# A change to a kernel

A Trainium2 kernel in Tile. Each change is traced through the code before it is run; then its result is given, and at the end why.

## The inputs

From the reference program:

~~~python
D_MODEL = 1024
BATCH = 1
SEQ = 512
DEPTH = 1
RET_HEADS = D_MODEL // 256
RET_QK_DIM = D_MODEL
RET_V_DIM = 2 * D_MODEL
RET_HEAD_QK = RET_QK_DIM // RET_HEADS
RET_HEAD_V = RET_V_DIM // RET_HEADS
RET_CHUNK = 128
ROPE_BASE = 10000.0
GN_EPS = 1e-5
CONV_DIM = D_MODEL
CONV_WIDTH = 31
LN_EPS = 1e-5
RMS_EPS = 1e-6
IN_SPLITS = (RET_QK_DIM, RET_QK_DIM, RET_V_DIM, RET_V_DIM, CONV_DIM, CONV_DIM, CONV_DIM, D_MODEL, D_MODEL)
IN_WIDTH = sum(IN_SPLITS)
MEM_LEN = 256
EPS = 1e-6
HEAD_DIM = 64
ATTN_WIDTH = D_MODEL // 2
ATTN_Q_HEADS = ATTN_WIDTH // HEAD_DIM
ATTN_KV_HEADS = 2
ATTN_REP = ATTN_Q_HEADS // ATTN_KV_HEADS
KV_WIDTH = ATTN_KV_HEADS * HEAD_DIM
WINDOW = 128
ATTN_BLOCK = 128
SGU_WIDTH = D_MODEL - ATTN_WIDTH
SGU_GROUP_DIM = 64
SGU_GROUPS = SGU_WIDTH // SGU_GROUP_DIM
SGU_CHUNK = 128
IN_WIDTH_2 = ATTN_WIDTH + 2 * KV_WIDTH + 2 * SGU_WIDTH
X_HEADS = 4
X_HEAD_DIM = D_MODEL // X_HEADS
N_GROUPS = 4
EXPERTS_PER_GROUP = 8
TOP_K = 2
MOE_BLOCK = 256
def setup_inputs(seed=0):
    out = dict(first_inputs(seed))
    for name, value in second_inputs(seed + 1).items():
        if name != "x":
            out[name + "_2"] = value
    return out
def setup_inputs(seed=0):
    import zlib
    import numpy as np
    out = dict(_drawn_inputs(seed))
    spreads = {}
    factors = {'conv_b': 4.25,
     'conv_ln_g': 4.19,
     'conv_ln_b': 8.0,
     'post_norm_g': 3.744,
     'q_norm_2': 2.953,
     'attn_sinks_2': 4.419,
     'sgu_norm_2': 4.14,
     'out_norm_sgu_2': 2.86,
     'norm_cross_2': 6.414,
     'norm_mem_2': 5.247,
     'cq_norm_2': 5.503,
     'ck_norm_2': 5.935,
     'norm_ffn_2': 8.0}
    for name, (base, spread) in spreads.items():
        noise = np.random.default_rng([zlib.crc32(name.encode()), seed]).standard_normal(out[name].shape)
        drawn = base * np.exp(spread * noise) if base else spread * noise
        out[name] = __import__('jax').numpy.asarray(drawn.astype(out[name].dtype))
    for name, factor in factors.items():
        out[name] = (out[name] * factor).astype(out[name].dtype)
    return out
~~~

## The kernel

This version passes the check below. Parts that the changes do not touch are left out, as marked.

~~~python
import math
from collections import deque
from contextlib import ExitStack
import numpy as np
import concourse.bass as bass
import concourse.tile as tile
from concourse import mybir
F32 = mybir.dt.float32
F32R = mybir.dt.float32r
I32 = mybir.dt.int32
BF16 = mybir.dt.bfloat16
U32 = mybir.dt.uint32
# ... lines 13 to 17 left out
T, D = 512, 1024
KT = D // 128
# ... lines 20 to 62 left out
def layouts(inp):
    d = {}
    d["ident"] = np.eye(128, dtype=np.float32)
# ... lines 66 to 68 left out
    d["sgwt"] = np.ascontiguousarray(np.asarray(inp["sgu_w_2"]).transpose(2, 0, 1))
    d["sgbt"] = np.ascontiguousarray(np.asarray(inp["sgu_b_2"]).T)
    d["rows"] = np.concatenate([np.asarray(inp[n]).reshape(-1) for n in R_SPEC])[None]
    d["gffn"] = np.ascontiguousarray(
        np.asarray(inp["norm_ffn_2"]).reshape(2, 128, 4).transpose(0, 2, 1).reshape(1, D))
    d["onorm"] = np.concatenate([np.asarray(inp["out_norm_attn_2"]), np.asarray(inp["out_norm_sgu_2"])])[None]
    d["wr"] = np.ascontiguousarray(np.concatenate(
        [np.asarray(inp["w_router_group_2"]), np.zeros((D, 4), np.float32)] + list(np.asarray(inp["w_router_expert_2"])), 1)
# ... lines 77 to 87 left out
def build(tc, I, out):
    nc = tc.nc
    V, A, G, PE = nc.vector, nc.scalar, nc.gpsimd, nc.tensor
    es = ExitStack()
    def pool(name, **kw):
        return tc.tile_pool(name=name, bufs=kw.pop("bufs", 1), reuse_waits="tile", **kw)
# ... lines 94 to 110 left out
    def mm(o, l, r, start, stop):
        PE.matmul(o, l, r, start=start, stop=stop)
    def mm3(o, ah, al, bh, bl, start, stop):
        mm(o, al, bh, start, False)
        mm(o, ah, bl, False, False)
        mm(o, ah, bh, False, stop)
# ... lines 117 to 124 left out
    def wload(parts, k0, nk=4):
        r = raws.next()
        c = 0
        for ap in parts:
# ... lines 129 to 138 left out
    def chunks(parts, kt):
        for k0 in range(0, kt, 4):
            r, n = wload(parts, k0)
            for s in range(2):
                yield k0 + 2 * s, *wsplit(r[:, 2 * s:2 * s + 2, :n], n, lo_engine[0]), n
    def proj_b(parts, xh, xl, kt, nbg=0, nbanks=4, between=()):
        b = [ps() for _ in range(nbanks)]
        between = dict(between)
        for k0, wh, wl, n in chunks(parts, kt):
# ... lines 148 to 156 left out
    def proj_a(parts, xh, xl, kt, nbg=0, tiles=NT):
        b = [ps() for _ in range(tiles)]
        for k0, wh, wl, n in chunks(parts, kt):
# ... lines 160 to 167 left out
    ident = cp.tile([128, 128], F32, name="ident")
    nc.scalar.dma_start(ident, I["ident"])
# ... lines 170 to 173 left out
    def rstd(o, ss, n, eps):
        V.tensor_scalar(o, ss, 1.0 / n, eps, OP.mult, OP.add)
        w = o.shape[1]
        G.tensor_tensor(o, o, mhalf[:, :w], op=OP.pow)
    def transpose(o, i):
        PE.transpose(o, i, ident[:i.shape[0], :i.shape[0]])
# ... lines 180 to 187 left out
    xscr = dp.tile([T, D], F32, name="xscr")
# ... lines 189 to 191 left out
    memt = zp.tile([128, 2, D], F32, name="memt")
    for m in range(2):
        nc.sync.dma_start(memt[:, m, :], I["mem_2"][0, m * 128:(m + 1) * 128, :])
    vec = cp.tile([128, V_N], F32, name="vec")
    nc.scalar.dma_start(vec, I["vec"])
# ... lines 197 to 199 left out
    junk = zp.tile([128, D], F32, name="junk")
# ... lines 201 to 219 left out
    def mem_scales():
        for m in range(2):
            A.activation(junk, memt[:, m, :], AF.Square, accum_out=ssm[:, m:m + 1])
        rstd(rsm, ssm, D, 1e-6)
        V.tensor_mul(rsm2, rsm, rsm)
    xt = zp.tile([128, NT, D], F32, name="xt")
    def x_load(m):
        nc.sync.dma_start(xt[:, m, :], I["x"][0, m * 128:(m + 1) * 128, :])
# ... lines 228 to 230 left out
    def ada_load(j, q):
        r = zp.tile([128, 4, 512], F32, name="adar", bufs=3)
        for i in range(2):
            c = i * D + j * 256
            nc.sync.dma_start(r[:, :, i * 256:i * 256 + 256],
                              I["w_ada"][0, q * 512:q * 512 + 512, c:c + 256].rearrange("(k p) n -> p k n", p=128))
# ... lines 237 to 242 left out
    def features(j):
        macc = zp.tile([128, 512], F32, name="macc", bufs=2)
        for q in range(2):
            if (j, q) not in adar:
                ada_next(1)
            r = adar.pop((j, q))
# ... lines 249 to 255 left out
        for i in range(4):
            mm(mo[:, i:i + 1], macc[:, i * 128:i * 128 + 128], onesf[:, :1], True, True)
# ... lines 258 to 277 left out
    def mem_proj(w):
# ... lines 279 to 291 left out
        for k0 in range(0, KT, 2):
            if k0 % 4 == 0:
                r = load(k0)
            if tb:
                mem_features(k0 // 2, tb.pop(0))
# ... lines 297 to 303 left out
    def key_norm(bk):
# ... lines 305 to 311 left out
        V.tensor_mul(by_tile(ss), by_tile(ss), rsm2.unsqueeze(2).to_broadcast([128, 2, 2]))
        rstd(rs, ss, 256, 1e-6)
        V.tensor_mul(by_tile(rs), by_tile(rs), rsm.unsqueeze(2).to_broadcast([128, 2, 2]))
        kns = []
        for m in range(2):
            kn = zp.tile([128, 2, 256], F32, name="kn", bufs=2)
            V.tensor_mul(kn, bk[m].rearrange("p (h d) -> p h d", h=2),
                         rs[:, 2 * m:2 * m + 2].unsqueeze(2).to_broadcast([128, 2, 256]))
            kns.append(kn)
        return kns
    def key_store(nb, kns):
# ... lines 323 to 332 left out
        G.dma_start(kscr[:, nb * 1024:nb * 1024 + 1024], kS.rearrange("p a b c -> p (a b c)"))
    def value_store(nb, bv):
        for m in range(2):
            vS = zp.tile([128, 512], F32, name="vS", bufs=2)
            A.activation(vS, bv[m], AF.Copy, scale=rsm[:, m:m + 1])
            G.dma_start(vscr[:, m * D + nb * 512:m * D + nb * 512 + 512], vS)
    ck, cv_ = I["w_ck_2"], I["w_cv_2"]
    EN = mybir.EngineType
    with tc.manual_schedule(engines={EN.PE, EN.DVE, EN.Activation}):
        bk = mem_proj(ck[:, :512])
        G.dma_start(cst, I["cst"])
# ... lines 344 to 352 left out
    rstd(rsx, ssx, D, 1e-6)
# ... lines 354 to 358 left out
    W = I["w_in"][0]
# ... lines 360 to 364 left out
    nc.sync.dma_start(pos, I["positions"].to_broadcast([128, T]))
# ... lines 366 to 379 left out
    nc.sync.dma_start(cw, I["cwt"])
# ... lines 381 to 388 left out
    def conv_half(hf):
# ... lines 390 to 394 left out
        for m in range(4):
# ... lines 396 to 399 left out
            st = {}
            def tap(j, k=k, ap=ap, st=st):
                if j == 0:
                    st["o"] = rp.tile([128, T], F32, name="cvo", bufs=2)
                    V.tensor_scalar(st["o"], ap[:, 0:T], cw[:, k, 0:1], vcol("conv_b", k), OP.mult, OP.add)
                else:
                    V.scalar_tensor_tensor(st["o"], ap[:, j:j + T], cw[:, k, j:j + 1], st["o"], op0=OP.mult, op1=OP.add)
                if j == 30:
                    if k == 0:
                        V.tensor_copy(csum, st["o"])
                    else:
                        V.tensor_add(csum, csum, st["o"])
                    G.dma_start(ascr[:, k, :], st["o"])
# ... lines 413 to 426 left out
    def ret_out(h, yH, yL, nbg):
        for nb in range(2):
            b = proj_b([I["w_ret_out"][0, h * 512:(h + 1) * 512, nb * 512:nb * 512 + 512]], yH, yL, 4, nbg)
# ... lines 430 to 438 left out
    for h in range(4):
        dec = rp.tile([128, T], F32, name="dec", bufs=1)
        G.dma_start(dec, I["dec"][h])
# ... lines 442 to 490 left out
        for it in range(NT):
# ... lines 492 to 495 left out
            st = sp.tile([128, 6], F32, name="bnst")
            V.bn_stats(st, b)
            mv = sp.tile([128, 2], F32, name="bnmv")
            V.bn_aggr(mv, st)
# ... lines 500 to 534 left out
    sgb = xp.tile([128, KT, T], F32, name="sgb")
    def gate_b(nb):
        b = proj_b(col(10240, nb), hH, hL, KT, 1)
        for m in range(4):
            A.activation(sgb[:, nb * 4 + m, :], b[m], AF.Sigmoid)
    gacc = xp.tile([128, D], F32, name="gacc")
    def ada_gate(k2):
        r = xp.tile([128, 2, D], F32, name="adg")
        G.dma_start(r, I["w_ada"][0, k2 * 256:k2 * 256 + 256, 2048:].rearrange("(k p) n -> p k n", p=128))
# ... lines 544 to 551 left out
    def gate_col():
        b = ps()
        for j in range(8):
            mm(b[:, j:j + 1], gacc[:, j * 128:j * 128 + 128], onesf[:, :1], True, True)
# ... lines 556 to 558 left out
    mm(mups, onesf, csum, True, True)
    gate_b(0)
    mu = xp.tile([128, T], F32, name="mu")
    V.tensor_scalar(mu, mups, 1.0 / D, None, OP.mult)
# ... lines 563 to 572 left out
    for m in range(NT):
        mm(b[:, m:m + 1], sqs[:, m * 128:m * 128 + 128], onesf[:, :1], True, True)
    rsl = sp.tile([128, 4], F32, name="rsl")
    rstd(rsl, b[:, :4], D, 1e-5)
    gate_b(1)
    b = ps()
    for m in range(NT):
        mm(b[:, m * 128:m * 128 + 128], rsl[:, m:m + 1].to_broadcast([128, 128]), ident, True, True)
# ... lines 581 to 597 left out
    for nb in range(2):
        b = proj_b([I["w_conv_out"][0, :, nb * 512:nb * 512 + 512]], cH, cL, KT)
        for m in range(4):
            k = nb * 4 + m
            V.tensor_mul(sgb[:, k, :], b[m], sgb[:, k, :])
            V.tensor_add(sgb[:, k, :], sgb[:, k, :], ya[:, k, :])
            split(gH[:, k, :], gL[:, k, :], sgb[:, k, :])
# ... lines 605 to 617 left out
    def alt(n, shape=(128, D)):
        two[n] += 1
        return lp.tile(list(shape), F32, name=f"{n}{two[n] % 2}")
    def gain(ap):
        g = alt("gain")
        G.dma_start(g, ap.to_broadcast([128, D]))
        return g
    def block(parts, kt=KT):
        return list(chunks(parts, kt))
    def tile_mm(ws, xh, xl, o):
        n = ws[0][3]
        kt = 2 * len(ws)
        for k0, wh, wl, _ in ws:
# ... lines 631 to 644 left out
    def norm_tile(x, g):
# ... lines 646 to 649 left out
        rstd(rs, ss, D, 1e-6)
        V.scalar_tensor_tensor(xs, x, rs, g, op0=OP.mult, op1=OP.mult)
        return xs
    gb = alt("gain")
    for nb in range(2):
        b = ps()
        for j in range(4):
            mm(b[:, j * 128:j * 128 + 128], gcol[:, nb * 4 + j:nb * 4 + j + 1].to_broadcast([128, 128]), ident, True, True)
        A.copy(gb[:, nb * 512:nb * 512 + 512], b)
    xr = [lp.tile([128, D], F32, name=f"xr{m}") for m in range(NT)]
    ssy = sp.tile([128, NT, 2], F32, name="ssy", bufs=1)
    g_mix = gain(I["norm_mix_2"].unsqueeze(0))
    xn, xT = [], []
    for nb in range(2):
        ws = block([I["w_out"][0, :, nb * 512:nb * 512 + 512]])
        s = slice(nb * 512, nb * 512 + 512)
        for m in range(NT):
            b = ps()
            tile_mm(ws, lambda k: gH[:, k, m * 128:m * 128 + 128], lambda k: gL[:, k, m * 128:m * 128 + 128], b)
            if nb == 1 and m > 1:
                xT.append(xtile(xn[m - 2]))
            A.copy(xr[m][:, s], b)
            A.activation(jk, b, AF.Square, accum_out=ssy[:, m, nb:nb + 1])
            if nb == 1:
                xi = lp.tile([128, D], F32, name=f"X{4 - m % 3}")
                G.dma_start(xi, I["x"][0, m * 128:(m + 1) * 128, :])
                s1 = sp.tile([128, 1], F32, name="ss1")
                V.tensor_add(s1, ssy[:, m, 0:1], ssy[:, m, 1:2])
                rs = sp.tile([128, 1], F32, name="rs1")
                rstd(rs, s1, D, 1e-6)
                V.scalar_tensor_tensor(xr[m], xr[m], rs, gb, op0=OP.mult, op1=OP.mult)
                V.tensor_add(xr[m], xr[m], xi)
                xn.append(norm_tile(xr[m], g_mix))
    p1.close()
    p5 = ExitStack()
    ap_ = p5.enter_context(pool("att"))
    pps.close()
    pps2 = ExitStack()
    pq = pps2.enter_context(pool("psum2", space=PSUM))
    def pmm():
        return pq.tile([128, 512], F32, name="pmm", bufs=3)
    def psc():
        return pq.tile([128, 512], F32, name="psc", bufs=2)
    def ptr():
        return pq.tile([128, 512], F32, name="ptr", bufs=2)
    def ppv():
        return pq.tile([128, 512], F32, name="ppv", bufs=1)
    psx[0] = ptr
    rows = ap_.tile([128, 904], F32, name="rows")
# ... lines 699 to 707 stand in the diff
    def bc(ap, n):
        return ap.unsqueeze(2).to_broadcast([128, ap.shape[1], n])
    W2 = I["w_in_2"]
    kT = ap_.tile([128, 2, 2, NT, 128], F32R, name="kT")
    vS = ap_.tile([128, NT, 128], F32, name="vS")
    r = raws.next().rearrange("p k n -> p (k n)").rearrange("p (k n) -> p k n", k=8)
    nc.sync.dma_start(r, W2[:, 512:768].rearrange("(k p) n -> p k n", p=128))
    wkv = []
    for s in range(2):
        w = [t.rearrange("p (k n) -> p k n", k=4) for t in wsp.next()]
        split(w[0], w[1], r[:, 4 * s:4 * s + 4, :], V)
        wkv.append(w)
    ws = block([W2[:, :512]])
    def xk(m):
        return (lambda k: xT[m][:, 0, k, :]), (lambda k: xT[m][:, 1, k, :])
    def head_norm(b, nh, g, o, perm):
        A.activation(jk[:, :nh * 64], b, AF.Square)
        ss = sp.tile([128, 8], F32, name="ss8")[:, :nh]
        V.tensor_reduce(ss, jk[:, :nh * 64].rearrange("p (h d) -> p h d", h=nh), AX.X, OP.add)
        rs = sp.tile([128, 8], F32, name="rs8")[:, :nh]
        rstd(rs, ss, 64, 1e-6)
        V.tensor_mul(o, b.rearrange("p (h d) -> p h d", h=nh), bc(rs, 64))
        V.tensor_mul(o, o, g[:, None, :].to_broadcast([128, nh, 64]))
    qb = []
    def kv_tile(m):
        b = psc() if m < 2 else pmm()
        for k in range(KT):
            w = wkv[k // 4]
            mm3(b[:, :256], xT[m][:, 0, k, :], xT[m][:, 1, k, :], w[0][:, k % 4], w[1][:, k % 4], k == 0, k == KT - 1)
        kn = ap_.tile([128, 2, 64], F32, name="kn", bufs=3)
        head_norm(b[:, :128], 2, kg, kn, False)
        A.copy(vS[:, m, :], b[:, 128:256])
        return kn
    def kv_keys(m, kn):
        bt = ptr()
        transpose(bt[:, :128], kn.rearrange("p h d -> p (h d)"))
        for s in range(2):
# ... lines 745 to 750 left out
    def q_mm(m):
        b = pmm()
        tile_mm(ws, *xk(m), b)
        return b
    def attend(m, b):
# ... lines 756 to 769 left out
        mask = cst[:, None, C_BAND + 256 - w:C_BAND + 256].to_broadcast([128, 2, w])
# ... lines 771 to 787 left out
        for j in range(4):
# ... lines 789 to 793 left out
                    transpose(bt[:, (s * nbk + q) * 128:(s * nbk + q) * 128 + 128], P[:, j, s, q * 128:q * 128 + 128])
            PT = ap_.tile([128, 512], F32, name="PT", bufs=1)
            if j % 2:
                V.tensor_copy(PT[:, :2 * w], bt[:, :2 * w])
            else:
                A.copy(PT[:, :2 * w], bt[:, :2 * w])
            for s in range(2):
                for q in range(nbk):
                    mm(bo[:, (s * 4 + j) * 64:(s * 4 + j) * 64 + 64],
                       PT[:, (s * nbk + q) * 128:(s * nbk + q) * 128 + 128],
                       vS[:, m0 + q, s * 64:s * 64 + 64], q == 0, q == nbk - 1)
        V.tensor_add(sm, sm, es_)
        V.reciprocal(sm, sm)
        t = ap_.tile([128, 8, 64], F32, name=f"at{m}")
        smh = sp.tile([128, 2, 4], F32, name="smh")
        V.tensor_copy(smh, sm.rearrange("p j s -> p s j"))
        V.tensor_mul(t, bo.rearrange("p (h d) -> p h d", h=8), bc(smh.rearrange("p s j -> p (s j)"), 64))
        at.append(t.rearrange("p h d -> p (h d)"))
    kns, qs = [], []
    def products(m):
        kns.append(kv_tile(m))
        qs.append(q_mm(m))
    products(0)
    products(1)
    for m in range(NT):
        if m < 2:
            xT.append(xtile(xn[m + 2]))
        kv_keys(m, kns[m])
        attend(m, qs[m])
        if m < 2:
            products(m + 2)
    ws = block([W2[:, 768:1280]])
    us = []
    for m in range(NT):
        b = pmm()
        tile_mm(ws, *xk(m), b)
        u = ap_.tile([128, 512], F32, name=f"u{m}")
        A.activation(u, b, AF.Gelu_apprx_tanh)
# ... lines 832 to 838 stand in the diff
        tile_mm(ws, *xk(m), b)
        vg = ap_.tile([128, 512], F32, name="qn")
        A.activation(vg, b, AF.Gelu_apprx_tanh)
        ss = sp.tile([128, 1], F32, name="ss1")
        A.activation(jk, vg, AF.Square, accum_out=ss)
        rs = sp.tile([128, 1], F32, name="rs1")
        rstd(rs, ss, 512, 1e-6)
        V.scalar_tensor_tensor(vg, vg, rs, sgn, op0=OP.mult, op1=OP.mult)
        bo = ppv()
        for g in range(8):
            mm(bo[:, g * 64:g * 64 + 64], sgw[:, g, :], vg[:, g * 64:g * 64 + 64], True, True)
        sg = ap_.tile([128, 8, 64], F32, name="qj")
        V.tensor_add(sg, bo.rearrange("p (g d) -> p g d", g=8), bc(sgb, 64))
        sg = sg.rearrange("p g d -> p (g d)")
        V.tensor_mul(sg, sg, us[m])
        ss = sp.tile([128, 2], F32, name="ss2")
        A.activation(jk, at[m], AF.Square, accum_out=ss[:, 0:1])
        A.activation(jk, sg, AF.Square, accum_out=ss[:, 1:2])
        rs = sp.tile([128, 2], F32, name="rs2")
        rstd(rs, ss, 512, 1e-6)
        xs = alt("xs")
        V.scalar_tensor_tensor(xs[:, :512], at[m], rs[:, 0:1], g_out[:, :512], op0=OP.mult, op1=OP.mult)
        V.scalar_tensor_tensor(xs[:, 512:], sg, rs[:, 1:2], g_out[:, 512:], op0=OP.mult, op1=OP.mult)
        mT.append(xtile(xs))
    def out_proj(w, xTs, nb, before=None, after=None):
        s = slice(nb * 512, nb * 512 + 512)
        ws = block([w[:, s]])
        for m in range(NT):
            b = pmm()
            tile_mm(ws, lambda k: xTs(m, 0, k), lambda k: xTs(m, 1, k), b)
            if before:
                before(m)
            V.tensor_add(xr[m][:, s], b, xr[m][:, s])
            if after:
                after(m)
    xn, xT = [], []
    g_crs = gain(I["norm_cross_2"].unsqueeze(0))
    mTs = lambda m, l, k: mT[m][:, l, k, :]
    out_proj(I["w_out_2"], mTs, 0)
    out_proj(I["w_out_2"], mTs, 1, lambda m: xT.append(xtile(xn[m - 2])) if m > 1 else None,
             lambda m: xn.append(norm_tile(xr[m], g_crs)))
    p5.close()
    p5 = ExitStack()
    ap_ = p5.enter_context(pool("crs"))
    p6 = ExitStack()
    op_ = p6.enter_context(pool("ot", side="right"))
    kT = ap_.tile([128, 4, 2, 256], F32, name="kT")
    nc.sync.dma_start(kT.rearrange("p h d m -> p (h d m)"), kscr)
# ... lines 887 to 893 stand in the diff
        for m in range(NT):
            b = pmm()
            tile_mm(ws, *xk(m), b)
            if nb == 0 and m < 2:
                xT.append(xtile(xn[m + 2]))
            ss = sp.tile([128, 2], F32, name="ss2")
            for h in range(2):
                A.activation(jk[:, :256], b[:, h * 256:h * 256 + 256], AF.Square, accum_out=ss[:, h:h + 1])
            rs = sp.tile([128, 2], F32, name="rs2")
            rstd(rs, ss, 256, 1e-6)
            qn = ap_.tile([128, 512], F32, name="qn", bufs=2)
            for h in range(2):
                s = slice(h * 256, h * 256 + 256)
                V.scalar_tensor_tensor(qn[:, s], b[:, s], rs[:, h:h + 1], cqg, op0=OP.mult, op1=OP.mult)
            bt = ptr()
            for j in range(4):
                transpose(bt[:, j * 128:j * 128 + 128], qn[:, j * 128:j * 128 + 128])
            qT = ap_.tile([128, 4, 128], F32, name="qT", bufs=2)
            A.copy(qT.rearrange("p j t -> p (j t)"), bt)
            bs = psc()
            for h in range(2):
                for dt in range(2):
                    mm(bs[:, h * 256:h * 256 + 256], qT[:, 2 * h + dt, :], kT[:, 2 * nb + h, dt, :], dt == 0, dt == 1)
            nm = sp.tile([128, 2], F32, name="nm2")
            V.tensor_reduce(nm, bs.rearrange("p (h t) -> p h t", h=2), AX.X, OP.max)
            V.tensor_scalar(nm, nm, -0.0625, None, OP.mult)
            P = ap_.tile([128, 2, 256], F32, name="P", bufs=2)
            sm = sp.tile([128, 2], F32, name="sm2")
            for h in range(2):
                A.activation(P[:, h], bs[:, h * 256:h * 256 + 256], AF.Exp, bias=nm[:, h:h + 1], scale=0.0625,
                             accum_out=sm[:, h:h + 1])
            V.reciprocal(sm, sm)
            for h in range(2):
                V.tensor_scalar(P[:, h], P[:, h], sm[:, h:h + 1], None, OP.mult)
            bt = ptr()
            for h in range(2):
                for q in range(2):
                    transpose(bt[:, (h * 2 + q) * 128:(h * 2 + q) * 128 + 128], P[:, h, q * 128:q * 128 + 128])
            PT = ap_.tile([128, 512], F32, name="PT", bufs=2)
            V.tensor_copy(PT, bt)
            bo = ppv()
            for h in range(2):
                for dt in range(2):
                    c = slice((2 * h + dt) * 128, (2 * h + dt) * 128 + 128)
                    f0 = (2 * nb + h) * 256 + dt * 128
                    for q in range(2):
                        mm(bo[:, c], vS[:, q, f0:f0 + 128], PT[:, (h * 2 + q) * 128:(h * 2 + q) * 128 + 128],
                           q == 0, q == 1)
            bb = bo.rearrange("p (k t) -> p k t", k=4)
            if nb == 0:
                o = op_.tile([128, 2, 4, 128], F32R, name=f"oT{m}")
            else:
                o = xslot([128, 2, 4, 128])
            oT.append(o)
            A.copy(o[:, 0], bb)
            V.tensor_sub(o[:, 1], bb, o[:, 0].bitcast(F32))
    p5.close()
    mp = es.enter_context(pool("moe"))
    pre = es.enter_context(pool("pre"))
    trib = mp.tile([128, 256], BF16, name="trib")
# ... lines 954 to 960 stand in the diff
    hm = []
    def mt_(name, *shape, dtype=F32):
        return mp.tile([128, *shape], dtype, name=name)
    def bcm(ap, n):
        return ap[:, None, :].to_broadcast([128, NT, n])
    lg = mt_("lg", NT, 40)
    v8 = mt_("v8", NT, 8)
    i8 = mt_("i8", NT, 8, dtype=U32)
    gi = mt_("gi", NT, 3)
    el = mt_("el", NT, 32)
    w8 = mt_("w8", NT, 8)
    j8 = mt_("j8", NT, 8, dtype=U32)
    o2 = mt_("o2", NT, 32)
    Mb = mt_("Mb", NT, 32, dtype=BF16)
    pre_ = mt_("pre", NT, 32, dtype=BF16)
    pm1 = mt_("pm1", NT, 32)
# ... lines 977 to 983 stand in the diff
    rb = []
    NE = 4
    iota64 = cst[:, None, C_IOTA:C_IOTA + 64].to_broadcast([128, NE, 64])
    def one_hot(o, m, places, E=V):
        ne = places.shape[1]
        E.tensor_tensor(o[:, m, :ne], iota64[:, :ne], bc(places, 64), OP.is_equal)
    def r_norm(m):
        x = xr[m]
        nc.scalar.dma_start(out[m * 128:m * 128 + 128, :], x)
        xs = alt("xs")
        ss = sp.tile([128, 1], F32, name="ss1")
        A.activation(xs, x, AF.Square, accum_out=ss)
        rt[m].update(xs=xs, ss=ss)
    def r_transpose(m):
        x = xr[m]
        h32 = mp.tile([128, KT, 128], F32, name="OH", bufs=2)
        for hf in range(2):
            b = ptr()
            for j in range(4):
                k = hf * 4 + j
                transpose(b[:, j * 128:j * 128 + 128], x[:, k * 128:k * 128 + 128])
            bb = b.rearrange("p (k t) -> p k t", k=4)
            A.copy(h32[:, hf * 4:hf * 4 + 4, :], bb)
        rt[m].update(h32=h32)
    def r_rstd(m):
        rt[m]["rs"] = sp.tile([128, 1], F32, name="rs1")
        rstd(rt[m]["rs"], rt[m]["ss"], D, 1e-6)
    def by_feature(ap):
        return ap.rearrange("t (c p k) -> t c k p", c=2, k=4)
    def tiles(ap):
        return ap.rearrange("t (c k p) -> t c k p", c=2, k=4)
    def r_scale(m):
        A.activation(tiles(rt[m]["xs"]), by_feature(xr[m]), AF.Copy, scale=rt[m]["rs"])
    def r_gain(m):
        V.tensor_mul(rt[m]["xs"], rt[m]["xs"], g_ffn)
        nc.scalar.dma_start(xscr[m * 128:m * 128 + 128, :], rt[m]["xs"])
    def r_high(m):
        h = xslot([128, 2, D])
# ... lines 1022 to 1025 left out
    def r_logits(m):
        b = rb[0][:, m * 40:m * 40 + 40]
        for k in range(KT):
            mm(b, rt[m]["h32"][:, k, :], wr[:, k, :], k == 0, k == KT - 1)
        rt[m].update(b=b)
    def r_choice(m):
# ... lines 1032 to 1045 left out
        elif m < NT - 1:
            V.tensor_add(pre_[:, m], pre_[:, m - 1], Mb[:, m])
    def r_place(m):
        b = rb[0][:, 160 + m * 32:192 + m * 32]
        if m:
            mm(b, trib[:, 128:], pre_[:, m - 1], True, False)
        mm(b, trib[:, :128], Mb[:, m], m == 0, True)
# ... lines 1053 to 1057 left out
    out_proj(I["w_co_2"], oTs, 0)
    ws = block([I["w_co_2"][:, 512:]])
# ... lines 1060 to 1067 left out
    for e in range(33):
        w1 = [("w1", e, c) for c in range(4)] if e < 32 else []
        w3 = [("w3", e, c) for c in range(4)] if e < 32 else []
        w2 = [("w2", e - 1, c) for c in range(4)] if e else []
        pieces += w1 + (w3 + w2 if e == 31 else w3[:2] + w2[:2] + w3[2:] + w2[2:])
    split_of, raw_of = {}, {}
    def piece_load(i):
        n, e, c = pieces[i]
        r = raws.next()
        w = I[n + "_2"][e]
        if n == "w2":
# ... lines 1079 to 1084 left out
            for j in range(2):
                raw_of[i + j] = r[:, j, :].rearrange("p (k n) -> p k n", k=2)
        else:
            nc.sync.dma_start(r, w[c * 256:c * 256 + 512, :].rearrange("(p k) n -> p k n", p=128))
            for j in range(2):
                raw_of[i + j] = r[:, 2 * j:2 * j + 2, :]
    def piece_hi(i):
        split_of[i] = [t.rearrange("p (k n) -> p k n", k=2) for t in wsp.next()]
        A.copy(split_of[i][0], raw_of[i])
    def piece_lo(i, E):
        E.tensor_sub(split_of[i][1], raw_of[i], split_of[i][0].bitcast(F32))
# ... lines 1096 to 1098 left out
    p8.enter_context(tc.manual_schedule(engines={EN.PE, EN.DVE, EN.Activation, EN.Pool}))
# ... lines 1100 to 1103 left out
    class Gather:
        def __init__(self, places, metas, gcol, ne, xget, OH=None):
            self.places, self.metas, self.gcol, self.ne, self.OH, self.k = places, metas, gcol, ne, OH, 0
            self.begun = deque()
            self.xg = [xget() for e in range(ne)]
        def start(self):
            if self.OH is None:
                self.OH = mp.tile([128, NT, NE, 64], F32R, name="OH", bufs=2)
                for m in range(NT):
                    one_hot(self.OH, m, self.places[:, m])
        def sums(self, b, k, tiles):
            w = self.ne * 64
            for l in range(2):
                for m in tiles:
                    mm(b[:, l * w:l * w + w], self.rows(k, l, m), self.OH[:, m, :self.ne], m == 0, m == NT - 1)
        def begin(self, k, bank):
            for l in range(2):
                for m in range(NT - 2):
                    if l == m == 0:
                        mm(bank, self.rows(k, l, m), self.OH[:, 0:NT + 1:NT].rearrange("p a e s -> p a (e s)"), True, False)
# ... lines 1124 to 1126 left out
        def rows(self, k, l, m):
            return hm[m][:, l, k * 128:k * 128 + 128]
        def more(self, bank, k, l, m, stop=False):
            mm(bank[:, l * 256:l * 256 + 256], self.rows(k, l, m), self.OH[:, m], False, stop)
        def step(self, n=1):
            ne, OH = self.ne, self.OH
            for k in range(self.k, self.k + n):
# ... lines 1134 to 1142 left out
                for e in range(ne):
                    o = self.xg[e][:, k, :].rearrange("p (l s) -> p l s", l=2)
# ... lines 1145 to 1149 left out
        def finish(self):
            ne, OH = self.ne, self.OH
            b = pget("pg")
            for e in range(ne):
                for m in range(NT):
                    mm(b[:64, e * 64:e * 64 + 34], OH[:, m, e, :].bitcast(F32), self.metas[:, m], m == 0, m == NT - 1)
            bb = b[:64, :ne * 64].rearrange("p (e c) -> p e c", e=ne)
            mg = mp.tile([128, NE], F32, name="mg", bufs=2)
# ... lines 1158 to 1160 left out
            ix = mp.tile([64, NE], F32, name="ix", bufs=2)
# ... lines 1162 to 1164 left out
            ii = mp.tile([64, NE], I32, name="ii", bufs=2)
# ... lines 1166 to 1170 left out
    def group(g, OH=None):
        return Gather(pm1[:, :, g * NE:g * NE + NE], meta, 2 + g * NE, NE, xgs.next, OH)
    def co(m, b, part):
        for k0, wh, wl, _ in ws[2 * part:2 * part + 2]:
# ... lines 1175 to 1224 left out
    OH0 = mp.tile([128, NT + 1, NE, 64], F32R, name="OH", bufs=2)
    V.memset(OH0[:, NT].bitcast(F32), 0.0)
    for m in range(2):
        r_place2(m)
        one_hot(OH0, m, pm1[:, m, :NE])
# ... lines 1230 to 1242 left out
    one_hot(OH0, 2, pm1[:, 2, :NE])
# ... lines 1244 to 1253 left out
    one_hot(OH0, 3, pm1[:, 3, :NE])
# ... lines 1255 to 1269 left out
        V.scalar_tensor_tensor(gs, ge, 1.0, gs, op0=OP.add, op1=OP.mult)
# ... lines 1271 to 1275 left out
        V.tensor_mul(el, el, bc(gs, 32))
        V.tensor_mul(o2, o2, bc(ge, 32))
        V.tensor_add(meta[:, :, 2:], el, o2)
    dat = mt_("dat", NT, 2, 2)
    pqv = mt_("pqv", NT, 2)
    pen = mt_("pen", NT, 2)
    pi = mt_("pi", NT, 2, dtype=I32)
    tg = mt_("tg", 32)
    ti = mt_("ti", 32, dtype=I32)
    def places():
        w32 = late_[:, 384:].rearrange("p (m e) -> p m e", m=NT)
        V.tensor_sub(el, Mb, o2)
        for c, o in enumerate((el, o2)):
            V.tensor_mul(w32, o, pm1)
            V.tensor_reduce(pqv[:, :, c], w32, AX.X, OP.add)
        V.tensor_scalar(pen, pqv, float(CAP), float(1 << 20), OP.is_gt, OP.mult)
        V.tensor_scalar(pqv, pqv, 32.0, -32.0, OP.mult, OP.add)
        V.tensor_add(pqv, pqv, gi[:, :, :2])
        V.tensor_add(pqv, pqv, pen)
        V.tensor_copy(pi, pqv)
    def table():
        for c, o in enumerate((gs, ge)):
            V.tensor_scalar(dat[:, :, c, 0], meta[:, :, 0], 1.0, None, OP.add)
            V.tensor_copy(dat[:, :, c, 1], o)
        for c in range(2):
            for m in range(NT):
                G.indirect_dma_start(out=slots[m], out_offset=bass.IndirectOffsetOnAxis(ap=pi[:, m, c:c + 1], axis=0),
                                     in_=dat[:, m, c, :], in_offset=None, bounds_check=CAP * 32 - 1, oob_is_err=False)
    def table_back():
        for m in range(NT):
            G.dma_start(rows[:64, 1, m * CAP:m * CAP + CAP], slots[m].rearrange("(s e) v -> s (e v)", e=32))
    def table_sum():
        t = rows[:64, 1, 512:512 + CAP]
        V.tensor_reduce(t, rows[:64, 1, :NT * CAP].rearrange("p (m v) -> p v m", m=NT), AX.X, OP.add)
        t = t.rearrange("p (e v) -> p e v", v=2)
        for l in range(2):
            V.tensor_copy(tg[l * 64:l * 64 + 64], t[:, :, 1])
        u = rows[:64, 1, 640:672]
# ... lines 1314 to 1319 stand in the diff
            mm(b, x[:, k, :], w[1][:, j, :], k == 0, False)
            mm(b, x[:, k, :], w[0][:, j, :], False, k == KT - 1)
    def up_whole(b, x, k0, w):
        for j in range(2):
            k = k0 + j
# ... lines 1325 to 1335 stand in the diff
            mm(b[:, c:c + 64], aS[:, q, f // 2 * 256 + f % 2:f // 2 * 256 + 256:2], cst[:, C_RR:C_RR + 64], True, True)
    def hidden(b):
        t = mp.tile([128, 256], F32, name="hs", bufs=2)
        A.activation(t, b[:, :256], AF.Silu)
        V.tensor_mul(t, t, b[:, 256:])
        hd = mp.tile([128, 4, 128], F32R, name="hd", bufs=2)
        t = t.rearrange("p (f s) -> p f s", f=4)
        split(hd[:, :, :64], hd[:, :, 64:], t)
        return hd
    def combine(yb, gate, idx, y=None):
        if y is None:
            y = lp.tile([128, D], F32, name="xs0")
        for q in range(2):
            c = slice(q * 512, q * 512 + 512)
            A.activation(y[:64, c], yb[q][:64], AF.Copy, scale=gate[:64])
            V.scalar_tensor_tensor(y[:64, c], yb[q][64:], gate[64:], y[:64, c], op0=OP.mult, op1=OP.add)
        G.indirect_dma_start(out=out, out_offset=bass.IndirectOffsetOnAxis(ap=idx[:, :1], axis=0),
                             in_=y[:64, :], in_offset=None, bounds_check=T - 1, oob_is_err=False,
                             compute_op=OP.add)
    p6 = ExitStack()
    pre2 = p6.enter_context(pool("pre2", side="right"))
    for n in ("q0", "q1"):
        raws.add((pre2, n, RAW, F32))
    raws.add((lp, "X0", RAW, F32))
    g0.step(4)
    st = [{} for e in range(32)]
    late = {}
    def after(i, d, f):
        late.setdefault(i + d, []).append(f)
    def prepare(i):
        if i % 2 == 0:
            if raws.i == 8 and len(raws.slots) == 8:
                for j in (1, 2, 3):
                    raws.add((lp, f"X{j}", RAW, F32))
            if raws.i == 11 and len(raws.slots) == 11:
                p6.close()
                raws.slots, raws.i = raws.slots[:5] + raws.slots[7:], 0
                xp2 = p6.enter_context(pool("xg2", side="right"))
                k = wsp.i % len(wsp.slots)
                wsp.slots, wsp.i = wsp.slots[k:] + wsp.slots[:k], 0
                wsp_add((xp2, "wh7"), (xp2, "wl7"))
                wsp.slots = wsp.slots[-1:] + wsp.slots[:-1]
            piece_load(i)
        if not whole(i):
            piece_hi(i)
            piece_lo(i, V)
    def s_copy1(e):
        st[e]["aS"] = lp.tile([128, 2, 512], F32, name="gain0")
        A.copy(st[e]["aS"][:, 0], st[e]["w1"])
    def s_add1(e):
        st[e]["b"] = pget("ph")
        add_parts(st[e]["b"], st[e]["aS"], 0)
    def s_copy3(e):
        A.copy(st[e]["aS"][:, 1], st[e]["w3"])
    def s_add3(e):
        add_parts(st[e]["b"], st[e]["aS"], 1)
    def s_hidden(e):
        st[e]["hd"] = hidden(st[e]["b"])
    def s_combine(e):
        y = xgs.next().rearrange("p k t -> p (k t)").bitcast(F32) if e == 31 else None
        if e < NE:
            gate, ids = g0.mg[:, e:e + 1], g0.ii[:, e:e + 1]
        else:
            gate, ids = tg[:, e:e + 1], ti[:64, e:e + 1]
        combine(st[e]["y"], gate, ids, y)
# ... lines 1401 to 1418 stand in the diff
    late_ = lp.tile([128, 512], F32, name="jk")
    cnt, exb = late_[:32, :128], late_[:32, 128:256]
    npre = mp.tile([128, 33], F32, name="npre")
    nblk = mp.tile([128, 1], I32, name="nblk")
    def blocks():
        b = pget("pg")
        for m in range(NT):
            mm(b[:32, :128], Mb[:, m], trib[:, 128:], m == 0, m == NT - 1)
        V.tensor_copy(cnt, b[:32, :128])
        V.tensor_scalar(exb, cnt, float(CAP), None, OP.is_gt)
        for j in range(2, T // CAP):
            V.scalar_tensor_tensor(exb, cnt, float(j * CAP), exb, op0=OP.is_gt, op1=OP.add)
    def blocks_before():
        b = pget("pg")
        mm(b[:, :33], exb, cst[:32, C_TRI:C_TRI + 33], True, True)
        V.tensor_copy(npre, b[:, :33])
        V.tensor_copy(nblk, npre[:, 32:33])
    done = 6
    for i, (n, e, c) in enumerate(pieces):
        look = 5 if i < 8 else 4 if i < len(pieces) - 10 else 3
        while done < len(pieces) and done < i + look:
            prepare(done)
            done += 1
        g = g0
        s_ = st[e]
        if e < NE:
            s_["xg"] = g.xg[e]
        if i in (1, 2):
            g.step(2)
        if i == 3:
            places()
# ... lines 1450 to 1461 stand in the diff
                s_[n] = pget("pa")
            if whole(i):
                up_whole(s_[n], s_["xg"], 2 * c, raw_of[i])
            else:
                up(s_[n], s_["xg"], 2 * c, split_of.pop(i))
# ... lines 1467 to 1474 stand in the diff
                after(i, 2, lambda e=e: s_add1(e))
            elif n == "w3":
                d = (1, 2, 3) if e < 31 else (0, 1, 3)
                after(i, d[0], lambda e=e: s_copy3(e))
                after(i, d[1], lambda e=e: s_add3(e))
                after(i, d[2], lambda e=e: s_hidden(e))
            else:
                after(i, 1 if e < 31 else 0, lambda e=e: s_combine(e))
        if n == "w3" and e == 1 and c == 3:
            after(i, 1, blocks)
            after(i, 5, blocks_before)
        if n == "w1" and e < 32:
# ... lines 1487 to 1494 stand in the diff
    jt = mp.tile([128, 1], F32, name="jt")
    V.memset(jt, 0.0)
    blk = mp.tile([128, 4], F32, name="cur")
    curi = mp.tile([128, 1], I32, name="curi")
    sel = mp.tile([128, 32], F32, name="sel")
    sl2 = mp.tile([128, 32], F32, name="sl2")
    pl = mp.tile([128, NT, 1], F32, name="pl")
    mt2 = mp.tile([128, NT, 34], F32, name="mt2")
    t32 = late_[:, 256:384].rearrange("p (m e) -> p m e", m=NT)
    V.tensor_copy(mt2, meta)
    _, (nv,) = nc.values_load_multi_w_load_instructions(nblk[0:1, 0:1], min_val=0, max_val=T * 2 // CAP)
    with tc.For_i(0, nv, 1):
        V.tensor_scalar(sel, npre[:, :32], jt, None, OP.is_le)
        V.tensor_scalar(sl2, npre[:, 1:33], jt, None, OP.is_gt)
        V.tensor_mul(sel, sel, sl2)
        V.tensor_mul(sl2, sel, iota32)
        V.tensor_reduce(blk[:, 0:1], sl2, AX.X, OP.add)
        V.tensor_mul(sl2, sel, npre[:, :32])
        V.tensor_reduce(blk[:, 1:2], sl2, AX.X, OP.add)
        V.tensor_sub(blk[:, 2:3], jt, blk[:, 1:2])
        V.tensor_scalar(blk[:, 2:3], blk[:, 2:3], float(CAP), float(CAP), OP.mult, OP.add)
        V.tensor_copy(curi, blk[:, 0:1])
        V.tensor_mul(t32, pm1, bcm(sel, 32))
        V.tensor_reduce(pl[:, :, 0], t32, AX.X, OP.add)
        V.tensor_scalar(pl[:, :, 0], pl[:, :, 0], blk[:, 2:3], None, OP.subtract)
        V.tensor_mul(t32, meta[:, :, 2:], bcm(sel, 32))
        V.tensor_reduce(mt2[:, :, 2], t32, AX.X, OP.add)
        V.tensor_scalar(jt, jt, 1.0, None, OP.add)
        ev = nc.sync.value_load(curi[0:1, 0:1], min_val=0, max_val=31)
        ga = Gather(pl, mt2, 2, 1, xgs.next)
# ... lines 1525 to 1531 stand in the diff
        for q, w in enumerate((w1, w3)):
            a = pget("pa")
            for k0 in (0, 4):
                r = raws.next()
                nc.sync.dma_start(r, w[k0 * 128:k0 * 128 + 512, :].rearrange("(p k) n -> p k n", p=128))
                for j in (0, 2):
                    up(a, ga.xg[0], k0 + j, wsplit(r[:, j:j + 2, :]))
            A.copy(aS[:, q], a)
            add_parts(b, aS, q)
        hd = hidden(b)
        yb = [pget("py") for _ in range(2)]
        for f in (0, 2):
            r = raws.next().rearrange("p (k a) b -> p k (a b)", k=2)
            nc.sync.dma_start(r, w2[f * 128:f * 128 + 256, :].rearrange("(p k) n -> p k n", p=128))
            for j in range(2):
                down(yb, hd, f + j, wsplit(r[:, j, :].rearrange("p (k n) -> p k n", k=2)))
        combine(yb, ga.mg[:, 0:1], ga.ii[:, 0:1])
    p6.close(); pps2.close(); p4.close(); es.close()
_INS = ["x", "positions", "w_ada", "w_in", "w_ret_out", "w_conv_out", "w_out", "mem_2", "norm_mix_2", "w_in_2",
        "w_out_2", "norm_cross_2", "w_cq_2", "w_ck_2", "w_cv_2", "w_co_2", "w1_2", "w3_2", "w2_2"]
def kernel(**inputs):
    import concourse.bacc as _bacc
    from concourse.bass_utils import run_bass_kernel_spmd as _run
    nc = _bacc.Bacc("TRN2", target_bir_lowering=False, num_devices=1)
    data = {name: np.ascontiguousarray(inputs[name]) for name in _INS}
    data.update(layouts(inputs))
    data["cst"], data["dec"] = const_tables()
    arrays, args = {}, {}
    for name, a in data.items():
        arrays[f"in_{name}_dram"] = a
        args[name] = nc.dram_tensor(f"in_{name}_dram", a.shape, mybir.dt.from_np(a.dtype), kind="ExternalInput").ap()
    out = nc.dram_tensor("out_0_dram", (T + CAP, D), F32, kind="ExternalOutput").ap()
    with tile.TileContext(nc) as tc:
        build(tc, args, out)
    r = _run(nc, [arrays], core_ids=[0])
    return r.results[0]["out_0_dram"][:T].reshape(1, T, D)
~~~

## The check

Each version is built for the chip and then run in the instruction-level simulator with its race detector on. The run must end, and the outputs must be finite and agree with the reference within bounds. A version can fail by a data race, a semaphore race, a deadlock, NaN or inf, wrong values, a read of memory that it has not written, or a refusal by the build. The simulator fills memory that was never written with NaN and refuses most reads of bytes that still belong to an earlier tile. Tile gives a tile its slot at its first write; tiles of one tag take their slots in the order in which the code first writes them, while other ready work may be reordered; a deadlock over slots is found when the kernel is built.

## Change 1, to the kernel above

~~~diff
--- before.py
+++ after.py
@@ -699,9 +699,9 @@
     G.dma_start(rows, I["rows"].to_broadcast([128, 904]))
     qg, kg, sink, sgn = rows[:, :64], rows[:, 64:128], rows[:, 128:136], rows[:, 136:648]
     sgb = ap_.tile([128, 8], F32, name="sgb")
-    G.dma_start(sgb, I["sgbt"])
+    nc.sync.dma_start(sgb, I["sgbt"])
     sgw = ap_.tile([128, 8, 128], F32, name="sgw")
-    G.dma_start(sgw, I["sgwt"])
+    nc.sync.dma_start(sgw, I["sgwt"])
     for j in range(4):
         js = slice(2 * j, 2 * j + 2)
         G.tensor_mul(sgw[:, js], sgw[:, js], cst[:, None, C_SGU:C_SGU + 128].to_broadcast([128, 2, 128]))
@@ -832,7 +832,7 @@
         us.append(u)
     ws = block([W2[:, 1280:1792]])
     g_out = alt("gain")
-    G.dma_start(g_out, I["onorm"].to_broadcast([128, D]))
+    nc.sync.dma_start(g_out, I["onorm"].to_broadcast([128, D]))
     mT = []
     for m in range(NT):
         b = pmm()
@@ -887,7 +887,7 @@
     vS = ap_.tile([128, 2, D], F32, name="vS")
     nc.sync.dma_start(vS.rearrange("p a b -> p (a b)"), vscr)
     cqg = ap_.tile([128, 256], F32, name="cqg")
-    G.dma_start(cqg, I["rows"][:, 648:].to_broadcast([128, 256]))
+    nc.sync.dma_start(cqg, I["rows"][:, 648:].to_broadcast([128, 256]))
     oT = []
     for nb in range(2):
         ws = block([I["w_cq_2"][:, nb * 512:nb * 512 + 512]])
@@ -954,7 +954,7 @@
     V.tensor_copy(trib[:, :128], cst[:, C_TRI:C_TRI + 128])
     V.tensor_copy(trib[:, 128:], onesf)
     wr = alt("gain", (128, KT, 40))
-    G.dma_start(wr, I["wr"])
+    nc.sync.dma_start(wr, I["wr"])
     for k in range(KT):
         V.tensor_scalar(wr[:, k, :], wr[:, k, :], vcol("norm_ffn_2", k), None, OP.mult)
     iota32 = cst[:, C_E32:C_E32 + 32]
@@ -977,7 +977,7 @@
     g_ffn = gain(I["gffn"])
     zero = alt("xs")
     V.memset(zero[:64], 0.0)
-    G.dma_start(out[T:T + 64, :], zero[:64])
+    nc.sync.dma_start(out[T:T + 64, :], zero[:64])
     for m in range(NT):
         nc.sync.dma_start(slots[m].rearrange("(p s) v -> p (s v)", p=64), zero[:64, :CAP])
     rt = [{} for m in range(NT)]
@@ -1314,6 +1314,7 @@
         V.tensor_scalar(u, t[:, :, 0], 0.0, float(1 << 20), OP.is_equal, OP.mult)
         V.scalar_tensor_tensor(u, t[:, :, 0], 1.0, u, op0=OP.subtract, op1=OP.add)
         V.tensor_copy(ti[:64], u)
+        V.tensor_copy(ti[64:, :31], u[:, 1:])
     def up(b, x, k0, w):
         for j in range(2):
             k = k0 + j
@@ -1325,11 +1326,15 @@
             mm(b, x[:, k, :].bitcast(F32), w[:, j, :], k == 0, k == KT - 1)
     def whole(i):
         n, e, c = pieces[i]
-        return n == "w1" and (c == 2 or e == 0 and c == 3)
+        return n == "w1" and (c == 2 or e == 0 and c == 3) or n == "w2" and e == 31 and c > 1
     def down(yb, hd, f, w):
         for q in range(2):
             mm(yb[q], hd[:, f], w[1][:, q, :], f == 0, False)
             mm(yb[q], hd[:, f], w[0][:, q, :], False, f == 3)
+    def down_whole(yb, hd, fs, ws):
+        for q in range(2):
+            for f, w in zip(fs, ws):
+                mm(yb[q], hd[:, f].bitcast(F32), w[:, q, :], False, f == 3)
     def add_parts(b, aS, q):
         for f in range(4):
             c = (q * 4 + f) * 64
@@ -1401,18 +1406,18 @@
     def fetch(o, ids):
         G.indirect_dma_start(out=o, out_offset=None, in_=xscr, in_offset=bass.IndirectOffsetOnAxis(ap=ids, axis=0),
                              bounds_check=T - 1, oob_is_err=False)
-    def turn(x):
+    def turn(x, p):
         b = pget("pg")
         for k in range(KT):
-            transpose(b[:, k * 64:k * 64 + 64], x[:, k * 128:k * 128 + 128])
+            PE.transpose(b[:, k * 64:k * 64 + 64], x[p:p + 64, k * 128:k * 128 + 128], ident[p:p + 64, p:p + 64])
         return b.rearrange("p (k s) -> p k s", k=KT)
     def parts(b, xg):
         A.copy(xg[:, :, :64], b)
         V.tensor_sub(xg[:, :, 64:], b, xg[:, :, :64].bitcast(F32))
     def s_fetch(e):
-        fetch(rows[:64, e % 2], ti[:64, e:e + 1])
+        fetch(rows[:, e // 2 % 2], ti[:, e:e + 1])
     def s_turn(e):
-        st[e]["xb"] = turn(rows[:64, e % 2])
+        st[e]["xb"] = turn(rows[:, e // 2 % 2], e % 2 * 64)
     def s_parts(e):
         st[e]["xg"] = xgs.next()
         parts(st[e]["xb"], st[e]["xg"])
@@ -1450,12 +1455,12 @@
             gates()
         if i == 4:
             rows = lp.tile([128, 2, D], F32, name="X4")
-            G.memset(rows[:64], 0.0)
+            G.memset(rows, 0.0)
             table()
         if i == 11:
             g.finish()
             table_back()
-        if i == 18:
+        if i == 24:
             table_sum()
         if n != "w2":
             if c == 0:
@@ -1467,8 +1472,12 @@
         else:
             if c == 0:
                 s_["y"] = [pget("pg" if e == 31 else "py") for _ in range(2)]
-            down(s_["y"], s_["hd"], c, split_of.pop(i))
-        raw_of.pop(i)
+            if not whole(i):
+                down(s_["y"], s_["hd"], c, split_of.pop(i))
+            elif c == 3:
+                down_whole(s_["y"], s_["hd"], (2, 3), (raw_of[i - 1], raw_of[i]))
+        if not (n == "w2" and e == 31 and c == 2):
+            raw_of.pop(i)
         if c == 3:
             if n == "w1":
                 after(i, 1, lambda e=e: s_copy1(e))
@@ -1487,8 +1496,8 @@
             if c == 1 and NE <= e + 1 < 32:
                 after(i, 0, lambda e=e: s_turn(e + 1))
                 after(i, 1, lambda e=e: s_parts(e + 1))
-            if c == 3 and NE <= e + 2 < 32:
-                after(i, 0, lambda e=e: s_fetch(e + 2))
+            if c == 3 and e % 2 == 0 and NE <= e + 2 < 32:
+                after(i, 1 if e == 2 else 0, lambda e=e: s_fetch(e + 2))
         for f in late.pop(i, ()):
             f()
     p8.close()
@@ -1525,7 +1534,7 @@
         ga.start()
         ga.finish()
         fetch(rows[:64, 0], ga.ii[:, 0:1])
-        parts(turn(rows[:64, 0]), ga.xg[0])
+        parts(turn(rows[:, 0], 0), ga.xg[0])
         w1, w3, w2 = (I[n][bass.ds(ev, 1)].rearrange("o k n -> (o k) n") for n in ("w1_2", "w3_2", "w2_2"))
         aS = lp.tile([128, 2, 512], F32, name="gain0")
         b = pget("ph")
~~~

### Trace

1. The diff in order.
- Attention constants: `sgb` and `sgw` loads move from `G` to `nc.sync`.
- `g_out` (a "gain" slot), `cqg`, `wr` (a "gain" slot) and the zero store to `out[T:T+64]` move likewise.
- `table_sum`: adds `ti[64:, :31]` from `u[:, 1:]`.
- `whole`: also true for w2 of expert 31 with c = 2, 3. `down_whole` is new and accumulates into `yb`.
- `turn`: takes a partition base p and slices `x` and `ident` at p.
- `s_fetch` and `s_turn`: 128-partition gathers into `rows[:, e // 2 % 2]`.
- Memset of `rows` covers 128 partitions; `table_sum` moves from i = 18 to i = 24.
- The w2 branch and `raw_of.pop` become conditional. Fetch runs for even e only, one piece later at e = 2. The dynamic loop calls `turn(rows[:, 0], 0)`.

2. Are the moved DMAs legal on the sync queue? Each is F32 to F32, with no cast, no accumulate and no indirection. The Trainium skill's DMA page gives cast, accumulate and indirect DMAs to the GpSimd queue, so a plain or broadcast load may go from SP. Sources keep the partition as dim 0, and descriptor counts are far below 65,535 per engine. Legal.

3. Could the moved loads lose an order that the Pool queue gave? `sgw` is read by `G.tensor_mul(sgw[:, js], ...)`. That is a tile dependency and gets a semaphore; a queue never ordered the completion of a DMA before a Pool read anyway. `sgb`, `g_out`, `cqg` and `wr` are each read through their tile, after the load in code. No order is lost.

4. Could the zero store race with the accumulates on `out`? `nc.sync.dma_start(out[T:T + 64, :], zero[:64])` writes rows 512..575. The scalar-queue stores write `out[m*128:m*128+128]`, rows 0..511, disjoint. `combine` names all of `out` with `bounds_check=T - 1`, so it touches rows 0..511 only, and the tracked overlap makes it wait as it must for the scalar-queue stores. `zero` is written by `V.memset(zero[:64], 0.0)` first, and the `slots` stores already read it from sync. Closed.

5. Could the sync queue stall on a slot in a cycle? `g_out` takes a gain slot whose earlier tile (`gb`, two back) has its last reader in the w_out block. `wr` replaces `g_out`, whose readers are the `xs` products before the first `out_proj`. Neither release needs a sync load issued later. `zero` waits for an `xs` slot, as the following `slots` stores on sync do. No cycle.

6. Piece indices. Taking the list as empty before the printed loop: expert 0 gives w1 at 0..3 and w3 at 4..7. For e ≥ 1 the base is 8 + 12(e-1): e = 1 at 8, e = 2 at 20, e = 3 at 32, e = 4 at 44, e = 31 at 368. For e = 31, w1 is 368..371, w3 372..375, w2 of expert 30 376..379; then w2 of expert 31 380..383. The total of 384 equals 32 × 12.

7. Is `ti` written before the first fetch? e = 2, c = 3 is i = 23; `after(i, 1 if e == 2 else 0, ...)` puts `s_fetch(4)` at the end of iteration 24. `if i == 24: table_sum()` stands near the top of iteration 24, before `late.pop(i, ())`. So the write precedes the read in code, and the dependency orders Pool after Vector. The delay of one is exactly what makes this hold. `tg` and `ti` in `s_combine` are used only for e ≥ NE, later still.

8. Are the ids right in both halves? `u` is `rows[:64, 1, 640:672]`, 32 columns; `u[:, 1:]` is 31 columns and `ti[64:, :31]` is [64, 31]. Column e of the upper half holds expert e+1. Fetched columns are 4, 6, ..., 30; column 30 holds expert 31. `ti[64:, 31]` is never written and never read, because `s_combine` takes `ti[:64, e:e+1]`. The copy has one SBUF input on partitions 0..63 and an output on 64..127, the same form as the printed `tg[l * 64:l * 64 + 64]` copy at l = 1. Right.

9. Fetch and turn order over the two halves of `rows`.
- Fetch 4 at 24 into slot 0; turn 4 at i = 33, p = 0; turn 5 at i = 45, `5 // 2 % 2` = 0, p = 64.
- Fetch 6 at i = 47 into slot 1, after `table_sum` finished with slot 1; turn 6 at 57, turn 7 at 69.
- Fetch 8 at 71 into slot 0, after turn 5.
- Middle: fetch 16 at e = 14, i = 167, slot 0; its previous reader turn 13 (slot 0) is at e = 12, i = 141.
- Last: fetch 30 at e = 28, i = 335; turn 30 at e = 29, i = 345; turn 31 at e = 30, i = 357.
Every turn follows its fetch and every fetch follows the last turn of its half.

10. Does any turn read unwritten bytes? Out-of-range ids leave a row untouched. `G.memset(rows, 0.0)` at i = 4 now covers partitions 64..127 in both halves, so an unfetched row is zero or older finite data. In slot 1, partitions 0..63 may hold table scratch, finite up to about 2^20. Those rows end in `combine` with ids beyond `T - 1` and are dropped.

11. Is the transpose at base 64 legal? The input is `x[64:128, 128 columns]`, the identity `ident[64:128, 64:128]`, a true 64 × 64 identity. Both operands start at partition 64, and the TensorE page of the Trainium skill allows row starts at 0/32/64/96. The output is [128, 64] at partition 0, eight of them filling 512 columns, one bank. Could different row tiles write one bank at once? All eight in a turn share one row tile, and another user of that bank waits for the Activation and Vector reads in `parts`. Closed.

12. The unsplit w2 pieces. `prepare(382)` loads both halves of one raw slot (382 is even) and skips the split for 382 and 383. At 382 neither `down` nor the pop runs; at 383 `down_whole` gets `raw_of[382]` and `raw_of[383]`. `raw_of[i + j]` is viewed `k=2`, [128, 2, 512], the same indexing as the split tiles. No later piece takes that slot, and the dynamic loop's reuse is tracked.

13. Is the sum complete? Piece 380 starts with f = 0, 381 adds f = 1, `down_whole` adds f = 2 and f = 3 with start False and stop at f = 3, for each q. `hd[:, f].bitcast(F32)` holds high in columns 0..63 and low in 64..127; both multiply the full F32 weight, and `combine` adds the halves. This equals the split product or better. Both operands are F32, as in `up_whole`. `hd` for 31 is made at 375 + 3 = 378, before 380.

14. Skipping two `wsp.next()` calls shifts the later rotation only; each slot is taken through a fresh tile, so no stale pair remains. `turn(rows[:, 0], 0)` slices partitions 0..63, the ones that `fetch(rows[:64, 0], ...)` wrote.

15. Weighing: no fault was found. The riskiest new access is the first 128-wide gather through `ti[:, 4:5]`; it is closed by `after(i, 1 if e == 2 else 0, ...)` against `if i == 24: table_sum()`. The residual risk lies in left-out lines and builder rules for the base-64 transpose. The forecast is a pass.

Verdict before the run: it passes the check (chance of passing: 86 in 100).

### Result

The version passed the check. It also gave the right result on a Trainium2 chip.

## Why change 1 passed

A near version read memory that it had not written, or went out of bounds:

~~~text
RuntimeError: Attempt to read data for sbuf tensor ti_8607 (id: 1056) accessed memory that's potentially conflicting with
  - vS_7364 (line 887, 
~~~

From that version to this one:

~~~diff
--- before.py
+++ after.py
@@ -1461,5 +1461,5 @@
             g.finish()
             table_back()
-        if i == 26:
+        if i == 24:
             table_sum()
         if n != "w2":
@@ -1498,5 +1498,5 @@
                 after(i, 1, lambda e=e: s_parts(e + 1))
             if c == 3 and e % 2 == 0 and NE <= e + 2 < 32:
-                after(i, 0, lambda e=e: s_fetch(e + 2))
+                after(i, 1 if e == 2 else 0, lambda e=e: s_fetch(e + 2))
         for f in late.pop(i, ()):
             f()
~~~

The easiest place to break is the first gather for expert 4. `s_fetch(4)` reads `ti[:, e:e + 1]`, and the only writers of `ti` are the two copies in `table_sum`.

Expert 2's w1 pieces are 20 to 23, so its c = 3 piece is i = 23. In the passing version `after(i, 1 if e == 2 else 0, ...)` moves the fetch to the end of iteration 24. `if i == 24: table_sum()` stands earlier in that same iteration, so both halves of `ti` column 4 are written first, and Tile orders the gather after them.

The near version had `if i == 26: table_sum()` and `after(i, 0, ...)`. Its fetch was therefore issued in iteration 23, three iterations before any write of `ti`. Its message fits: the read of `ti_8607` met bytes still tied to `vS_7364`, a tile of the earlier cross-attention part. The message does not name the reading instruction; `s_fetch(4)` is the likely one.

The deciding rule comes from the code and the stated check: in unrolled code Tile by itself orders a read only after writes that precede it in the code, and a tile has its slot only from its first write. The later fetches, from i = 47 on, come after the table in both versions. That the near version's `s_fetch(4)` would gather by stale ids on a chip was not run.

The trace in hindsight. The forecast was right. Step 7 decided it: `s_fetch(4)` is issued at the end of iteration 24, after `table_sum()`, and "The delay of one is exactly what makes this hold". Recounted, expert 2's w1 ends at 23, the last w2 pieces are 380 to 383, and the total is 384. The fetch and turn indices of step 9 also agree with the code.



Step 6 rested on left-out lines, taking the list as empty before the loop. The near version's failure agrees with i = 23. Step 14 partly rested on a guess about the rotation of `wsp`. The simulator pass and the correct chip result settle the open doubt about the base-64 transpose in step 11 for this kernel.

To carry over. When a deferred gather and the step that writes its index table are moved in an unrolled schedule, compute the iteration of the first gather and of the table's write. If they are equal, check which stands first within the iteration.
